# # Moving part of the early projections and the first block's second top-k half into the first expert block, with the matching retiming on the SP, PE, ACT and vector queues

A Trainium2 kernel in raw Bass, reviewed for correctness before it was run.

## The reference

~~~python
import jax, jax.numpy as jnp
from jax import lax
import numpy as np
D_MODEL = 1024
BATCH = 1
SEQ = 1024
DEPTH = 1
DEC_BATCH = 8
DEC_SEQ = 1
PAST_LEN = 1024
PAGE_SIZE = 128
D_MIX = D_MODEL
RET_HEADS = 4
RET_DK = 128
RET_DV = 128
RET_QK_WIDTH = RET_HEADS * RET_DK
RET_WIDTH = RET_HEADS * RET_DV
RET_CHUNK = 128
ROPE_BASE = 10000.0
SWA_Q_HEADS = 8
SWA_KV_HEADS = 2
SWA_HD = 64
SWA_GROUP = SWA_Q_HEADS // SWA_KV_HEADS
SWA_WIDTH = SWA_Q_HEADS * SWA_HD
SWA_KV_WIDTH = SWA_KV_HEADS * SWA_HD
WINDOW = 128
SWA_BLOCK = WINDOW
IN_WIDTHS = (RET_QK_WIDTH, RET_QK_WIDTH, RET_WIDTH, RET_WIDTH, SWA_WIDTH, SWA_KV_WIDTH, SWA_KV_WIDTH)
D_IN = sum(IN_WIDTHS)
IN_SPLITS = tuple(int(v) for v in np.cumsum(IN_WIDTHS)[:-1])
PEER_HEADS = 8
PEER_N_KEYS = 128
PEER_N_EXPERTS = PEER_N_KEYS * PEER_N_KEYS
PEER_D_QUERY = 256
PEER_D_HALF = PEER_D_QUERY // 2
PEER_TOPK = 16
PEER_BLOCK = 128
RMS_EPS = 1e-6
kernel_name = "hymba_retention_swa_sink_peer_step"
def rms_norm(x, g):
    xf = x.astype(jnp.float32)
    y = xf * lax.rsqrt(jnp.mean(xf * xf, axis=-1, keepdims=True) + RMS_EPS)
    return (y * g.astype(jnp.float32)).astype(x.dtype)
def rotate_pairs(x, pos):
    half = x.shape[-1] // 2
    inv = 1.0 / (ROPE_BASE ** jnp.linspace(0.0, 1.0, half, dtype=jnp.float32))
    ang = pos.astype(jnp.float32)[:, None] * inv[None, :]
    cos = jnp.cos(ang)[:, None, :].astype(x.dtype)
    sin = jnp.sin(ang)[:, None, :].astype(x.dtype)
    xr = x.reshape(*x.shape[:-1], half, 2)
    x1, x2 = xr[..., 0], xr[..., 1]
    return jnp.stack([x1 * cos - x2 * sin, x1 * sin + x2 * cos], axis=-1).reshape(x.shape)
def project_in(xn, w_in, pos):
    b, l, _ = xn.shape
    qr, kr, vr, gr, qs, ks, vs = jnp.split(xn @ w_in, IN_SPLITS, axis=-1)
    qr = rotate_pairs(qr.reshape(b, l, RET_HEADS, RET_DK), pos)
    kr = rotate_pairs(kr.reshape(b, l, RET_HEADS, RET_DK), pos) * (RET_DK ** -0.5)
    vr = vr.reshape(b, l, RET_HEADS, RET_DV)
    qs = qs.reshape(b, l, SWA_Q_HEADS, SWA_HD)
    ks = ks.reshape(b, l, SWA_KV_HEADS, SWA_HD)
    vs = vs.reshape(b, l, SWA_KV_HEADS, SWA_HD)
    return qr, kr, vr, gr, qs, ks, vs
def ret_log_decay():
    return jnp.log(1.0 - 2.0 ** (-5.0 - jnp.arange(RET_HEADS, dtype=jnp.float32)))
def retention_chunk(q, k, v, state):
    L = q.shape[1]
    lg = ret_log_decay()
    t = jnp.arange(L, dtype=jnp.float32)
    diff = t[:, None] - t[None, :]
    causal = diff >= 0
    dmask = jnp.where(causal[None], jnp.exp(jnp.where(causal, diff, 0.0)[None] * lg[:, None, None]), 0.0)
    scores = jnp.einsum('blhd,bmhd->bhlm', q, k) * dmask.astype(q.dtype)[None]
    o = jnp.einsum('bhlm,bmhe->blhe', scores, v)
    q_decay = jnp.exp((t + 1.0)[:, None] * lg[None, :]).astype(q.dtype)
    o = o + jnp.einsum('blhd,bhde->blhe', q, state) * q_decay[None, :, :, None]
    k_decay = jnp.exp((L - 1.0 - t)[:, None] * lg[None, :]).astype(q.dtype)
    new_state = (state * jnp.exp(L * lg).astype(q.dtype)[None, :, None, None]
                 + jnp.einsum('blhd,blhe->bhde', k * k_decay[None, :, :, None], v))
    return o, new_state
def retention_prompt(q, k, v):
    b, s = q.shape[0], q.shape[1]
    nc = s // RET_CHUNK
    to_chunks = lambda a: jnp.moveaxis(a.reshape(b, nc, RET_CHUNK, *a.shape[2:]), 1, 0)
    s0 = jnp.zeros((b, RET_HEADS, RET_DK, RET_DV), v.dtype)
    def step(st, qkv):
        o, st = retention_chunk(qkv[0], qkv[1], qkv[2], st)
        return st, o
    s_final, o = lax.scan(step, s0, (to_chunks(q), to_chunks(k), to_chunks(v)))
    return jnp.moveaxis(o, 0, 1).reshape(b, s, RET_HEADS, RET_DV), s_final
def retention_output(o, g):
    of = o.astype(jnp.float32)
    of = of * lax.rsqrt(jnp.mean(of * of, axis=-1, keepdims=True) + RMS_EPS)
    o = of.astype(o.dtype).reshape(*o.shape[:2], RET_WIDTH)
    return o * jax.nn.silu(g)
def sink_attention(q, k, v, q_pos, k_pos, sinks):
    qg = q.reshape(*q.shape[:-2], SWA_KV_HEADS, SWA_GROUP, SWA_HD)
    s = jnp.einsum('...qkgd,...skd->...kgqs', qg, k).astype(jnp.float32) * (SWA_HD ** -0.5)
    rel = q_pos[..., :, None] - k_pos[..., None, :]
    mask = (rel >= 0) & (rel < WINDOW) & (k_pos[..., None, :] >= 0)
    s = jnp.where(mask[..., None, None, :, :], s, -jnp.inf)
    sink = sinks.astype(jnp.float32).reshape(SWA_KV_HEADS, SWA_GROUP, 1, 1)
    m = jnp.maximum(jnp.max(s, axis=-1, keepdims=True), sink)
    p = jnp.exp(s - m)
    p = p / (jnp.sum(p, axis=-1, keepdims=True) + jnp.exp(sink - m))
    o = jnp.einsum('...kgqs,...skd->...qkgd', p.astype(v.dtype), v)
    return o.reshape(*q.shape[:-2], SWA_WIDTH)
def swa_prompt(q, k, v, sinks):
    b, s = q.shape[0], q.shape[1]
    nb = s // SWA_BLOCK
    qb = q.reshape(b, nb, SWA_BLOCK, SWA_Q_HEADS, SWA_HD)
    kb = k.reshape(b, nb, SWA_BLOCK, SWA_KV_HEADS, SWA_HD)
    vb = v.reshape(b, nb, SWA_BLOCK, SWA_KV_HEADS, SWA_HD)
    prev = lambda a: jnp.concatenate([jnp.zeros_like(a[:, :1]), a[:, :-1]], axis=1)
    kk = jnp.concatenate([prev(kb), kb], axis=2)
    vv = jnp.concatenate([prev(vb), vb], axis=2)
    pos_b = jnp.arange(s, dtype=jnp.int32).reshape(nb, SWA_BLOCK)
    k_pos = jnp.concatenate([pos_b - SWA_BLOCK, pos_b], axis=1)
    o = sink_attention(qb, kk, vv, pos_b, k_pos, sinks)
    return o.reshape(b, s, SWA_WIDTH)
def peer_block(xt, peer_w_q, peer_sub_keys, peer_u, peer_v):
    t = xt.shape[0]
    q = (xt @ peer_w_q).reshape(t, PEER_HEADS, 2, PEER_D_HALF)
    s = jnp.einsum('thcd,hcnd->thcn', q, peer_sub_keys).astype(jnp.float32)
    sv, si = lax.top_k(s, PEER_TOPK)
    cand = sv[..., 0, :, None] + sv[..., 1, None, :]
    cand_idx = si[..., 0, :, None] * PEER_N_KEYS + si[..., 1, None, :]
    best, sel = lax.top_k(cand.reshape(t, PEER_HEADS, PEER_TOPK * PEER_TOPK), PEER_TOPK)
    idx = jnp.take_along_axis(cand_idx.reshape(t, PEER_HEADS, PEER_TOPK * PEER_TOPK), sel, axis=-1)
    gates = jax.nn.softmax(best, axis=-1).astype(xt.dtype)
    h = jnp.einsum('thkd,td->thk', peer_u[idx], xt)
    a = jax.nn.gelu(h, approximate=False) * gates
    return jnp.einsum('thk,thkd->td', a, peer_v[idx])
def peer_ffn(x, peer_w_q, peer_sub_keys, peer_u, peer_v):
    shape = x.shape
    xt = x.reshape(-1, shape[-1])
    t = xt.shape[0]
    nb = -(-t // PEER_BLOCK)
    xt = jnp.pad(xt, ((0, nb * PEER_BLOCK - t), (0, 0))).reshape(nb, PEER_BLOCK, shape[-1])
    out = lax.map(lambda xb: peer_block(xb, peer_w_q, peer_sub_keys, peer_u, peer_v), xt)
    return out.reshape(-1, shape[-1])[:t].reshape(shape)
def finish_layer(x, o_ret, g_ret, o_swa, w_out, norm2_g, peer_w_q, peer_sub_keys, peer_u, peer_v, final_g):
    h = x + jnp.concatenate([retention_output(o_ret, g_ret), o_swa], axis=-1) @ w_out
    h = h + peer_ffn(rms_norm(h, norm2_g), peer_w_q, peer_sub_keys, peer_u, peer_v)
    return rms_norm(h, final_g)
def setup_inputs(seed: int = 0) -> dict:
    key = jax.random.key(seed)
    ks = jax.random.split(key, 15)
    f = jnp.float32
    nrm = lambda k, shp, sc: jax.random.normal(k, shp, f) * sc
    return {
        "x_prompt": nrm(ks[0], (BATCH, SEQ, D_MODEL), 1.0),
        "x_sample": nrm(ks[1], (DEC_BATCH, DEC_SEQ, D_MODEL), 1.0),
        "state_ret": nrm(ks[2], (DEC_BATCH, RET_HEADS, RET_DK, RET_DV), 1.0),
        "cache_swa_k": nrm(ks[3], (DEC_BATCH, WINDOW, SWA_KV_HEADS, SWA_HD), 1.0),
        "cache_swa_v": nrm(ks[4], (DEC_BATCH, WINDOW, SWA_KV_HEADS, SWA_HD), 1.0),
        "norm1_g": 1.0 + nrm(ks[5], (D_MODEL,), 0.02),
        "w_in": nrm(ks[6], (D_MODEL, D_IN), D_MODEL ** -0.5),
        "swa_sinks": nrm(ks[7], (SWA_Q_HEADS,), 0.5),
        "w_out": nrm(ks[8], (D_MIX, D_MODEL), D_MIX ** -0.5),
        "norm2_g": 1.0 + nrm(ks[9], (D_MODEL,), 0.02),
        "peer_w_q": nrm(ks[10], (D_MODEL, PEER_HEADS * PEER_D_QUERY), D_MODEL ** -0.5),
        "peer_sub_keys": nrm(ks[11], (PEER_HEADS, 2, PEER_N_KEYS, PEER_D_HALF), PEER_D_HALF ** -0.5),
        "peer_u": nrm(ks[12], (PEER_N_EXPERTS, D_MODEL), D_MODEL ** -0.5),
        "peer_v": nrm(ks[13], (PEER_N_EXPERTS, D_MODEL), PEER_HEADS ** -0.5),
        "final_g": 1.0 + nrm(ks[14], (D_MODEL,), 0.02),
    }
def reference(x_prompt, x_sample, state_ret, cache_swa_k, cache_swa_v, norm1_g, w_in, swa_sinks,
              w_out, norm2_g, peer_w_q, peer_sub_keys, peer_u, peer_v, final_g):
    y_p = x_prompt
    y_s = x_sample
    for _ in range(DEPTH):
        s_len = y_p.shape[1]
        pos_p = jnp.arange(s_len, dtype=jnp.int32)
        qr, kr, vr, gr, qs, ks, vs = project_in(rms_norm(y_p, norm1_g), w_in, pos_p)
        o_ret, state_ret_p = retention_prompt(qr, kr, vr)
        o_swa = swa_prompt(qs, ks, vs, swa_sinks)
        swa_k_p = ks[:, -WINDOW:]
        swa_v_p = vs[:, -WINDOW:]
        y_p = finish_layer(y_p, o_ret, gr, o_swa, w_out, norm2_g, peer_w_q, peer_sub_keys,
                           peer_u, peer_v, final_g)
        d_len = y_s.shape[1]
        pos_s = PAST_LEN + jnp.arange(d_len, dtype=jnp.int32)
        qr, kr, vr, gr, qs, ks, vs = project_in(rms_norm(y_s, norm1_g), w_in, pos_s)
        o_ret, state_ret_s = retention_chunk(qr, kr, vr, state_ret.astype(vr.dtype))
        kk = jnp.concatenate([cache_swa_k.astype(ks.dtype), ks], axis=1)
        vv = jnp.concatenate([cache_swa_v.astype(vs.dtype), vs], axis=1)
        k_pos = jnp.concatenate([PAST_LEN - WINDOW + jnp.arange(WINDOW, dtype=jnp.int32), pos_s])
        o_swa = sink_attention(qs, kk, vv, pos_s, k_pos, swa_sinks)
        swa_k_s = kk[:, -WINDOW:]
        swa_v_s = vv[:, -WINDOW:]
        y_s = finish_layer(y_s, o_ret, gr, o_swa, w_out, norm2_g, peer_w_q, peer_sub_keys,
                           peer_u, peer_v, final_g)
    return (y_p, y_s, state_ret_p, swa_k_p, swa_v_p, state_ret_s, swa_k_s, swa_v_s)
_drawn_inputs = setup_inputs
def setup_inputs(seed=0):
    import zlib
    import numpy as np
    out = dict(_drawn_inputs(seed))
    spreads = {}
    factors = {'swa_sinks': 30.469, 'final_g': 8.122}
    for name, (base, spread) in spreads.items():
        noise = np.random.default_rng([zlib.crc32(name.encode()), seed]).standard_normal(out[name].shape)
        drawn = base * np.exp(spread * noise) if base else spread * noise
        out[name] = __import__('jax').numpy.asarray(drawn.astype(out[name].dtype))
    for name, factor in factors.items():
        out[name] = (out[name] * factor).astype(out[name].dtype)
    return out
~~~

## The kernel before

This version passed the check below.

Parts that the change does not touch are left out, as marked.

~~~python
from contextlib import ExitStack
import numpy as np
import concourse.bass as bass
from concourse import mybir
F32 = mybir.dt.float32
U32 = mybir.dt.uint32
ALU = mybir.AluOpType
ACT = mybir.ActivationFunctionType
AX = mybir.AxisListType.X
P = 128
D = 1024
KC = D // P
SEQ = 1024
NB = SEQ // P
NS = 8
NTOK = SEQ + NS
SPAD = 32
RH, HD = 4, 128
QH, KVH, SD = 8, 2, 64
GRP = QH // KVH
D_IN = 4 * RH * HD + QH * SD + 2 * KVH * SD
C_Q, C_K, C_V, C_G = 0, 512, 1024, 1536
C_QS, C_KS, C_VS = 2048, 2560, 2688
C_MIX = C_G
PH, TK, NK = 8, 16, 128
NHC = 2 * PH
NSC = NHC * NK
SLOTS = PH * TK
HALF = SLOTS // 2
RING = 8
ROWW = 2 * D
HP = P // 2
PAIRS = SLOTS // 2
HPAIRS = PAIRS // 2
EDGE = 4
TICKS = SLOTS
ROUNDS = SLOTS // RING
NCH = 8
CW = D_IN // NCH
BANKS = 4
STG = 4
TILES = NB + 1
LCH = 16
LW = D_IN // LCH
LATE_TILES = [(1,)] * LCH + [(2, 3)] * LCH + [(4, 5, 6, 7, NB)] * LCH
PIECES = [(l, l % LCH, n) for l, tiles in enumerate(LATE_TILES) for n in tiles]
FIRST_OF = {l: min(q for q, piece in enumerate(PIECES) if piece[0] == l) for l in range(3 * LCH)}
LAST_OF = {l: max(q for q, piece in enumerate(PIECES) if piece[0] == l) for l in range(3 * LCH)}
FIRST_TILE = LAST_OF[LCH - 1] + 1
EARLY = LAST_OF[2 * LCH - 1] + 1
AHEAD = EARLY - 20
SKEW = 12
HALFWAY = LAST_OF[2 * LCH + LCH // 2 - 1] + 1
EPS = 1e-6
K_SCALE = HD ** -0.5
S_SCALE = SD ** -0.5
LOG_DECAY = np.log(1.0 - 2.0 ** (-5.0 - np.arange(RH)))
STEP_DECAY = [float(v) for v in np.exp(LOG_DECAY)]
BLOCK_DECAY = [float(v) for v in np.exp(P * LOG_DECAY)]
MASKED = -1e30
TAKEN = -3.0e38
class Steps:
    def __init__(self, eng, sem):
        self.eng, self.sem, self.n = eng, sem, 0
    def did(self, ins):
        self.n += 1
        ins.then_inc(self.sem, 1)
    def sync(self):
        self.eng.wait_ge(self.sem, self.n)
END = 1 << 30
def key_tick(done):
    if done < 16:
        return 12 + done * 28 // 16
    if done < 24:
        return 55 + (done - 16) * 6 // 8
    return 71 if done < 2 * NHC else END
GAP_TICKS = [74, 76, *range(95, TICKS, 2), *range(TICKS + 1, TICKS + 24, 2), TICKS + 27]
def late_tick(q):
    if q < EARLY:
        return 1 + (q - AHEAD) * 2
    gap, at = divmod(q - EARLY, HALFWAY - EARLY)
    chunk, tile = divmod(at, 5)
    return gap * TICKS + GAP_TICKS[chunk * 4 + min(tile, 3)]
def advance(steps, due, now):
    while due <= now:
        due = next(steps, END)
    return due
def hold(eng, sem, count):
    eng.wait_ge(sem, count)
    eng.nop(nofuse=True)
def build(nc, A, out):
    ctx = ExitStack()
    with ctx:
        def sb(name, shape, dt=F32):
            return ctx.enter_context(nc.sbuf_tensor(name, shape, dt))
        def sem(name):
            return ctx.enter_context(nc.semaphore(name))
# ... lines 98 to 124 left out
        ps = ctx.enter_context(nc.psum_tensor("ps", [P, 8, 512], F32))
        acc = ps[:, 0:2, :].rearrange("p a b -> p (a b)")
        quarter = [ps[g * SPAD:g * SPAD + NS, 0, 0:256] for g in range(4)]
        F = [ps[:, 2 + i, :] for i in range(6)]
        SA, SB = F[5], F[4]
        def heads_of(j):
            return (F[0], F[1]) if j == 0 else (F[2], F[3])
        def FF(a, b):
            return ps[:, 2 + a:2 + b, :].rearrange("p a b -> p (a b)")
# ... lines 134 to 189 left out
        def token_rows(n):
            return NS if n == NB else P
        def of_tile(tiles, n, k):
            return tiles[:, n * D + k * P:n * D + (k + 1) * P]
        def of_sample(tiles, k):
            return tiles[:, 4 * D + k * SPAD:4 * D + (k + 1) * SPAD]
        def tokens_T(n, k):
            if n == 0:
                return xT_first[:, k * P:(k + 1) * P]
            if n < 4:
                return xT_early[:, (n - 1) * D + k * P:(n - 1) * D + (k + 1) * P]
            return of_sample(xT_kept, k)[:, 0:NS] if n == NB else of_tile(xT_kept, n - 4, k)
        def late_T(n, k):
            return tokens_T(n, k) if n < 4 else of_tile(xT_late, n - 4, k)
        def late_w(l):
            if l < 2 * LCH:
                return w_early[l % 3], ld_late[l % 3], l // 3 + 1
            return w_late[l % 2], ld_late[l % 2], 2 * LCH // 3 + 1 + (l - 2 * LCH) // 2 + 1
        def late_stage(q):
            return (stg_early if q < EARLY else stg_late)[q % STG]
        ld_first, ld_const, ld_skT = sem("ld_first"), sem("ld_const"), sem("ld_skT")
        ld_g1, ld_xT_first, ld_xT_kept, ld_xT_early = sem("ld_g1"), sem("ld_xT_first"), sem("ld_xT_kept"), sem("ld_xT_early")
# ... lines 212 to 217 left out
        st_xT, ld_xT, ret_taken = sem("st_xT"), sem("ld_xT"), sem("ret_taken")
        keyw_mm, keyw_out = sem("keyw_mm"), sem("keyw_out")
        root_in, root_out = sem("root_in"), sem("root_out")
        counted, rstd_ready, xT_ready = sem("counted"), sem("rstd_ready"), sem("xT_ready")
# ... lines 222 to 250 left out
        proj_d = nc.dram_tensor("proj_scratch", [NTOK, D_IN], F32).ap()
        xT_d = nc.dram_tensor("xT_scratch", [P, 4 * D + KC * SPAD], F32).ap()
        quarters_d = nc.dram_tensor("quarters_scratch", [P, D_IN], F32).ap()
# ... lines 254 to 257 left out
        N_CONST = 9 + NS
# ... lines 259 to 262 left out
        def _(sp):
            def load_x(n):
                if n >= 5:
                    sp.wait_ge(counted, {5: 2, 6: 3, 7: 6, 8: 7}[n])
                src = x_s if n == NB else x_p[n * P:(n + 1) * P, :]
                sp.dma_start(token_places[place_of[n]][0:token_rows(n), :], src).then_inc(ld_x[place_of[n]], 16)
            def load_w(c):
# ... lines 270 to 273 left out
            def load_wqT(n):
                if n < 4:
                    sp.wait_ge(pj_mm, NCH - 1 + n // 2)
                else:
                    sp.wait_ge(keyw_mm, 2 * (n - 4) + 2)
                sp.dma_start(wqT[n % 4], A["wqT"][n]).then_inc(ld_wq[n % 4], 16)
            def load_late(l):
                if 2 <= l < 2 * LCH:
                    sp.wait_ge(pj_mm, NCH + (LAST_OF[l - 3] + 1 if l > 2 else 0))
                elif l >= 2 * LCH and l % (LCH // 2) >= 2:
                    sp.wait_ge(pj_mm, NCH + LAST_OF[l - 2] + 1)
                buf, landed, _ = late_w(l)
                sp.dma_start(buf, A["w_in"][l % LCH]).then_inc(landed, 16)
            def store_late(q):
                _, c, n = PIECES[q]
                rows_d = quarters_d if n == NB else proj_d[n * P:(n + 1) * P, :]
                sp.wait_ge(pj_out, NCH + q + 1)
                sp.dma_start(rows_d[:, c * LW:(c + 1) * LW], late_stage(q)).then_inc(st_pj[q % STG], 16)
# ... lines 292 to 294 left out
            def late_loads():
                for l in range(LCH + 3, 2 * LCH):
                    if LAST_OF[l - 3] >= AHEAD:
                        yield late_tick(LAST_OF[l - 3]) + 1
                        load_late(l)
                for part_ in range(2):
                    l0 = 2 * LCH + part_ * LCH // 2
                    yield late_tick(FIRST_OF[l0]) - 5
                    sp.wait_ge(o_mm, 2 * part_ + 4)
                    sp.dma_start(xT_late, xT_d).then_inc(ld_xT, 16)
                    for l in range(l0, l0 + LCH // 2):
                        if l > l0 + 1:
                            yield late_tick(LAST_OF[l - 2]) + 1
                        load_late(l)
            def late_stores():
                for q in range(AHEAD, len(PIECES)):
                    yield late_tick(q) + 6
                    store_late(q)
            def sample():
                yield SAMPLE_AT
                sp.wait_ge(o_mm, 8)
                late_stored(len(PIECES))
                sp.dma_start(quarters, quarters_d).then_inc(sm["quarters"], 16)
                sp.dma_start(ropes[0:NS, :], A["c_rope"][SEQ:NTOK, :]).then_inc(sm["columns"], 16)
                sp.dma_start(kw, A["cache_swa_k"]).then_inc(sm["kw"], 16)
                yield SAMPLE_AT + 9
                sp.wait_ge(sm["merged"], 3)
                sp.dma_start(proj_d[SEQ:NTOK, C_KS:D_IN], projs[0:NS, C_KS:D_IN]).then_inc(sm["own_kv"], 16)
                sp.dma_start(vw, A["cache_swa_v"]).then_inc(sm["vw"], 16)
# ... lines 324 to 347 left out
                sp.dma_start(out[5], st_s).then_inc(st_state, 16)
            def move_picks(b, half):
                sp.wait_ge(topk_done, b * 2 + (half + 1))
                sp.dma_start(stage[HP:P, half, 0], moving[0:HP, half]).then_inc(moved[half], 16)
                sp.dma_start(stage[0:HP, half, 1], moving[HP:P, half]).then_inc(moved[half], 16)
            def load_columns(b):
                late_stored({1: FIRST_TILE, 2: EARLY, 3: EARLY}.get(b, len(PIECES)))
                sp.dma_start(proj[:], proj_d[b * P:(b + 1) * P, :]).then_inc(ld_proj, 16)
                sp.dma_start(rope, A["c_rope"][b * P:(b + 1) * P, :]).then_inc(ld_proj, 16)
# ... lines 357 to 359 left out
            def load_wo(b):
                if b == 1:
                    sp.wait_ge(pj_mm, NCH + EARLY)
                    late_stored(EARLY)
                elif b == 2:
                    sp.wait_ge(pj_mm, NCH + HALFWAY)
                    late_stored(HALFWAY)
                elif b == 3:
                    sp.wait_ge(pj_mm, NCH + len(PIECES))
                    late_stored(len(PIECES))
                else:
                    sp.wait_ge(st_state, 16)
                sp.dma_start(wof, A["w_out"]).then_inc(ld_wo, 16)
# ... lines 373 to 416 left out
            for dst, src in ((g2b, A["norm2_g"]), (gfb, A["final_g"])):
                sp.dma_start(dst[:], rows_of(src, D)).then_inc(ld_gains, 16)
            load_residual(0)
            for n in range(12, NHC):
                load_wqT(n)
            for n in range(7, TILES):
                load_x(n)
            for q in range(AHEAD):
                l = PIECES[q][0]
                if q == LAST_OF[l] and l + 3 < 2 * LCH:
                    load_late(l + 3)
                store_late(q)
                if q == 8:
                    move_picks(0, 0)
                elif q == 19:
                    move_picks(0, 1)
                    load_columns(1)
            loads_, stores_, sample_ = late_loads(), late_stores(), sample()
            due = [next(loads_), next(stores_), next(sample_)]
            def late(b, tick):
                for now in range(b * TICKS + tick + 1):
                    due[0] = advance(loads_, due[0], now)
                    due[1] = advance(stores_, due[1], now)
                    due[2] = advance(sample_, due[2], now)
            for b in range(NB):
                if b:
                    late(b, 6)
                    store_y(b - 1)
                    late(b, 2 + SKEW)
                    move_picks(b, 1)
                if b == NB - 1:
                    break
                if b:
                    load_columns(b + 1)
                late(b, 36 + SKEW)
                if b < 4:
                    load_wo(b + 1)
                late(b, 40 + SKEW)
                load_residual(b + 1)
                late(b, 104 + SKEW)
                move_picks(b + 1, 0)
            sp.wait_ge(st_y, 16 * NB)
            sp.wait_ge(residual_in, NB)
            sp.dma_start(h[0:NS, :], x_s).then_inc(ld_res, 16)
            sp.wait_ge(mixs_ready, NB)
            sp.dma_start(out[2][0].rearrange("h d e -> d h e"), state[:]).then_inc(st_misc, 16)
# ... lines 463 to 471 left out
        def _(pool):
            def fetch(r, experts):
                nc.gpsimd.indirect_dma_start(row[r], None, A["peer_uv"],
                                             bass.IndirectOffsetOnAxis(ap=experts, axis=0)
                                             ).then_inc(ld_row[r], 16)
            hold(pool, keyw_mm, 2 * NHC)
            hold(pool, o_mm, 2)
            for b in range(NB):
# ... lines 480 to 491 left out
        def _(pe):
# ... lines 493 to 507 left out
            def project_late(q):
# ... lines 509 to 512 left out
                if q == FIRST_OF[l]:
                    if q in (EARLY, HALFWAY):
                        pe.wait_ge(ld_xT, 16 if q == EARLY else 32)
                    pe.wait_ge(landed, 16 * count)
                if q >= 2:
# ... lines 518 to 521 left out
                for k in range(KC):
                    if n == NB:
                        group = k % 4
                        mm = nc.tensor.matmul(o[group * SPAD:(group + 1) * SPAD, :], of_sample(xT_late, k), w[:, k, :],
                                              start=(k < 4), stop=(k >= 4), skip_group_check=True)
                    else:
                        mm = nc.tensor.matmul(o, late_T(n, k), w[:, k, :], start=(k == 0), stop=(k == KC - 1))
                mm.then_inc(pj_mm, 1)
                late_done[0] = q + 1
            def late_pieces():
                for q in range(AHEAD, len(PIECES)):
                    yield late_tick(q)
                    project_late(q)
            def key_weights():
                pe.wait_ge(ld_skT, 16)
                for n in range(NHC):
                    pe.wait_ge(ld_wq[n % 4], 16 * (n // 4 + 1))
                    for half in range(2):
                        pe.wait_ge(keyw_out, 2 * n + half + 1)
                        for k in range(4):
                            mm = nc.tensor.matmul(acc[:, (half * 4 + k) * P:(half * 4 + k + 1) * P],
# ... lines 543 to 546 left out
            sq = sT[:, 64:96].rearrange("p (i s) -> p i s", i=GRP)
            def sample():
                yield SAMPLE_AT + 4
                pe.wait_ge(sm["quarters"], 16)
# ... lines 551 to 631 left out
            def mixing(b):
# ... lines 633 to 656 left out
                if 1 <= b < 4:
                    pe.wait_ge(pj_out, NCH + late_done[0])
                elif b == 4:
                    pe.wait_ge(sm["vb_used"], NS)
                for hh in range(RH):
# ... lines 662 to 706 left out
            def picking(b, rows, at):
# ... lines 708 to 710 left out
                if b == 0:
                    pe.wait_ge(ld_wo_first, 16)
                else:
                    pe.wait_ge(ld_wo, 16 * min(b, 4))
                weights = wo_first if b == 0 else wo
                for n in range(2):
                    for k in range(KC):
                        lhsT = xT[:, k * P:(k + 1) * P] if rows == P else mixTs[:, k * NS:(k + 1) * NS]
                        mm = nc.tensor.matmul(F[2 + n][0:rows, :], lhsT, weights[:, k, n * 512:(n + 1) * 512],
                                              start=(k == 0), stop=(k == KC - 1))
                        if k % 2 and k < KC - 1:
                            yield at + n * 5 + k * 5 // 8 + 1
                    mm.then_inc(o_mm, 1)
                    if n == 0:
                        yield at + 5
                yield at + 18
                pe.wait_ge(x2_ready, b + 1)
                for k in range(KC):
                    t = T(FF(0, 2)[:, k * P:k * P + rows], x2[0:rows, k * P:(k + 1) * P], rows)
                t.then_inc(x2T_mm, 1)
                for n in range(4):
                    yield at + 21 + n * 4
                    if n == 0:
                        pe.wait_ge(x2T_out, b + 1)
                    if b == 0 and n == 2:
                        pe.wait_ge(keyw_out, 2 * NHC + 2)
                    for k in range(KC):
                        mm = nc.tensor.matmul(F[n][0:rows, :], xT[:, k * P:k * P + rows],
                                              keyw[:, k, n * 512:(n + 1) * 512],
                                              start=(k == 0), stop=(k == KC - 1))
                        if k % 2 and k < KC - 1:
                            yield at + 21 + n * 4 + k // 2 + 1
                    mm.then_inc(sc_mm, 1)
                if rows == P:
                    yield at + 44
                    pe.wait_ge(sc_out, b * 2 + 1)
                    for n in range(2):
                        for side in range(2):
# ... lines 749 to 751 left out
            def front(b):
                yield from mixing(b)
                yield from picking(b, P, PICK_AT)
            def fronts():
                for b in range(1, NB):
                    for tick in front(b):
                        yield (b - 1) * TICKS + SKEW + tick
                for tick in picking(NB, NS, LAST_AT):
                    yield (NB - 1) * TICKS + tick
            def add_residual(b):
                for n in range(2):
# ... lines 763 to 787 left out
            pe.wait_ge(pj_out, NCH)
            steps, keys = front(0), key_weights()
            due, key_due = next(steps), key_tick(0)
            for tick in range(TICKS):
                due = advance(steps, due, tick)
                key_due = advance(keys, key_due, tick)
            for q in range(AHEAD):
                project_late(q)
            pe.wait_ge(keyw_out, 2 * NHC + 2)
            pieces, sample_, steps = late_pieces(), sample(), fronts()
            late_due, sample_due, due = next(pieces), next(sample_), next(steps)
            for b in range(NB):
                if b:
                    pe.wait_ge(acc_out, b)
                add_residual(b)
                for p in range(PAIRS):
                    tick = 2 * p + 1
                    add_pair(b, p)
                    due = advance(steps, due, b * TICKS + tick)
                    late_due = advance(pieces, late_due, b * TICKS + tick)
                    sample_due = advance(sample_, sample_due, b * TICKS + tick)
                    if b == NB - 1 and p == SPREAD_PAIR:
                        due = advance(steps, due, NB * TICKS)
                        spread_samples()
            pe.wait_ge(acc_out, NB)
# ... lines 813 to 824 left out
        def _(act):
# ... lines 826 to 837 left out
            def late_out(q):
                act.wait_ge(pj_mm, NCH + q + 1)
                if q >= STG:
                    act.nop(nofuse=True)
                    act.wait_ge(st_pj[q % STG], 16 * (q // STG))
                if q == 0:
                    act.nop(nofuse=True)
                    hold(act, rstd_ready, 2)
                n = PIECES[q][2]
                scale = {} if n == NB else {"scale": tok_root[:, n:n + 1]}
                copy(late_stage(q), F[4 + q % 2][:, 0:LW], **scale).then_inc(pj_out, 1)
            def late_pieces():
                for q in range(AHEAD, len(PIECES)):
                    yield late_tick(q) + 4
                    late_out(q)
            def key_weights():
                for n in range(NHC):
                    for half in range(2):
                        act.wait_ge(keyw_mm, 2 * n + half + 1)
                        copy(keyw[:, half * 4:half * 4 + 4, n * NK:(n + 1) * NK],
                             acc[:, half * 512:(half + 1) * 512].rearrange("p (k n) -> p k n", k=4)
                             ).then_inc(keyw_out, 1)
                        yield key_tick(2 * n + half + 1)
            def sample():
                for n in range(3):
                    yield SAMPLE_AT + 6 + 2 * n
# ... lines 864 to 940 left out
            def picking(b, rows, at):
                yield at + 15
                root(hs2[0:rows, :])
                yield at + 20
                act.wait_ge(x2T_mm, b + 1)
                src, dst = FF(0, 2), xT
                if rows < P:
                    src = src.rearrange("p (k t) -> p k t", k=KC)[:, :, 0:rows]
                    dst = dst.rearrange("p (k t) -> p k t", k=KC)[:, :, 0:rows]
                copy(dst, src).then_inc(x2T_out, 1)
                if b == 0:
                    yield at + 25
                    root(tok_root[:, 1:TILES])
                for half in range(2):
                    yield at + 31 + half * 8
                    act.wait_ge(sc_mm, b * 4 + (2 * half + 2))
                    copy(proj[0:rows, half * D:(half + 1) * D], FF(2 * half, 2 + 2 * half)[0:rows, :]
                         ).then_inc(sc_out, 1)
                for half in range(2):
                    yield at + TOPK_AT + 19 + half * HALF_TICKS
                    act.wait_ge(best_shift, b * 2 + (half + 1))
                    part_ = gates[0:rows, half * HALF:(half + 1) * HALF]
                    nc.scalar.activation(part_, part_, ACT.Exp).then_inc(best_exp, 1)
            def front(b):
                yield from mixing(b)
                yield from picking(b, P, PICK_AT)
            def fronts():
                for b in range(1, NB):
                    for tick in front(b):
                        yield (b - 1) * TICKS + SKEW + tick
                for tick in picking(NB, NS, LAST_AT):
                    yield (NB - 1) * TICKS + tick
            def take_gates(b, half):
                act.wait_ge(moved[half], b * 32 + 32)
                copy(gateg[:, half], stage[:, half, :, 1]).then_inc(gates_taken, 1)
                act.wait_ge(gates_taken, b * 2 + (half + 1))
                act.nop(nofuse=True)
            def gate_diagonals(p):
                for side in range(2):
# ... lines 980 to 1002 left out
            root(tok_root[:, 0:1])
            hold(act, rstd_ready, 1)
            for c in range(NCH):
                first_out(c)
            steps, keys = front(0), key_weights()
            due, key_due = next(steps), key_tick(0)
            for tick in range(88):
                due = advance(steps, due, tick)
                key_due = advance(keys, key_due, tick)
            for q in range(AHEAD):
                late_out(q)
                due = advance(steps, due, 83 + q * 5 // 2)
            pieces, sample_, steps = late_pieces(), sample(), fronts()
            late_due, sample_due, due = next(pieces), next(sample_), next(steps)
            for b in range(NB):
                begin(b)
                if b:
                    sum_out(b - 1)
                for p in range(PAIRS):
                    tick = 2 * p + 1
                    weigh(b, p)
                    if b and p == 1:
                        root(fs2)
                    due = advance(steps, due, b * TICKS + tick)
                    late_due = advance(pieces, late_due, b * TICKS + tick)
                    sample_due = advance(sample_, sample_due, b * TICKS + tick)
                    if b == NB - 1 and p == SPREAD_PAIR:
                        due = advance(steps, due, NB * TICKS)
            act.wait_ge(sm["rowsx"], 1)
            act.nop(nofuse=True)
# ... lines 1033 to 1040 left out
        def _(v):
# ... lines 1042 to 1054 left out
            tell(used, RING)
            tell(keyw_out, 2)
            sample_roots = Steps(v, sm["root_out"])
            def root_begin(o, i, scale, into=root_in):
# ... lines 1059 to 1064 left out
            def root(o, i, scale):
                root_begin(o, i, scale)
                root_end(o)
            def whole(steps):
                return advance(steps, 0, TICKS)
            def gain(tokens_):
                across = tokens_.shape[1] // KC
# ... lines 1072 to 1117 left out
            def rotate(rows, pj, rp, temp):
# ... lines 1119 to 1133 left out
                me.sync()
            def gated_norm(rows, pj, o, sq, silu, sums, root_, silu_sem, count, done, at=0, between=(), into=root_in, of=roots):
                ov = o.rearrange("p (h e) -> p h e", h=RH)
                me.did(tt(sq, o, o, ALU.mult))
# ... lines 1138 to 1142 left out
                yield at + 2
                yield from between
                yield at + 5
                root_end(root_[0:rows, :], of)
# ... lines 1147 to 1151 left out
                me.sync()
                tt(pj[0:rows, C_MIX:C_MIX + 512], o, silu, ALU.mult).then_inc(done, 1)
            def sample():
                yield SAMPLE_AT + 12
                v.wait_ge(sm["columns"], 16)
# ... lines 1157 to 1195 left out
                me.sync()
                yield from gated_norm(NS, projs, o_s, prod, projs[0:NS, C_G:C_G + 512], ssqs, rstds, sm["silu_out"], 1,
                                      sm["mixr"], SAMPLE_AT + 63, (), sm["root_in"], sample_roots)
                for s in range(NS):
# ... lines 1200 to 1208 left out
            def mixing(b, mask):
# ... lines 1210 to 1215 left out
                else:
# ... lines 1217 to 1219 left out
                    v.nop(nofuse=True)
                yield from rotate(P, proj, rope, work)
                tell(roped)
                yield 11
# ... lines 1224 to 1240 left out
                if not first:
                    v.wait_ge(residual_in, b)
                    v.nop(nofuse=True)
                yield from sliding(b, 0, mask)
                yield 23
                v.wait_ge(ret_mm, b + 1)
                me.did(tt(o, o, F[0], ALU.add))
                me.sync()
                tell(ret_taken)
                yield from gated_norm(P, proj, o, xT[:, 512:1024], x2[:, 0:512], ssq, rstd, silu_ready, b + 1,
                                      mixr_ready, 24, sliding(b, 1, mask))
                yield 38
# ... lines 1253 to 1264 left out
            def sliding(b, j, mask):
# ... lines 1266 to 1280 left out
                ts(nmx[:, of], mx[:, of], -1.0, None, ALU.mult).then_inc(sw_nmax, 1)
            sc3 = proj[:, 0:NSC].rearrange("p (c n) -> p c n", c=NHC)
            cand8 = proj[:, 0:NSC].rearrange("p (h c) -> p h c", h=PH)
            HH = PH // 2
# ... lines 1285 to 1289 left out
            def rank(js, group, rowsof, v16, i16, at):
                for r8 in range(2):
                    first = r8 * 6 * len(js) // (2 * group)
                    for j in js:
                        if j and j % (2 * group) == 0:
                            yield at + first + j // (2 * group)
                        me.did(nc.vector.max(v16(j)[:, r8 * 8:r8 * 8 + 8], rowsof(j)))
# ... lines 1297 to 1299 left out
                    for j in js:
                        if j and j % group == 0:
                            yield at + first + j // group
                        me.did(nc.vector.max_index(i16(j)[:, r8 * 8:r8 * 8 + 8], v16(j)[:, r8 * 8:r8 * 8 + 8],
# ... lines 1304 to 1313 left out
            def rank_halves(b, half, rows, at):
                hold(v, sc_out, b * 2 + (half + 1))
                v3 = vals[0:rows].rearrange("p (c k) -> p c k", k=TK)
                i3 = inds.bitcast(U32)[0:rows].rearrange("p (c k) -> p c k", k=TK)
                yield from rank(range(PH), 4, lambda j: sc3[0:rows, half * PH + j, :], lambda j: v3[:, j, :],
                                lambda j: i3[:, j, :], at)
                yield at + 10
# ... lines 1321 to 1327 left out
            def choose(b, half, rows, at):
                b3 = best[0:rows].rearrange("p (h k) -> p h k", h=HH)
                pu = posn.bitcast(U32)[0:rows]
                p3 = pu.rearrange("p (h k) -> p h k", h=HH)
                yield from rank(range(HH), 2, lambda j: cand8[0:rows, half * HH + j, :], lambda j: b3[:, j, :],
                                lambda j: p3[:, j, :], at)
                abu = ab.bitcast(U32)[0:rows]
# ... lines 1335 to 1387 left out
            def picking(b, rows, at):
# ... lines 1389 to 1403 left out
                root_end(hs2[0:rows, :])
                stt(xv, hv, hs2[0:rows, :], g2b[0:rows, :], ALU.mult, ALU.mult).then_inc(x2_ready, 1)
                for half in range(2):
                    begin = at + TOPK_AT + half * HALF_TICKS
                    yield begin
                    yield from rank_halves(b, half, rows, begin)
                    yield begin + 11
                    yield from choose(b, half, rows, begin + 11)
                    yield from number(b, half, rows, begin + 19)
            def front(b, mask):
                yield from mixing(b, mask)
                yield from picking(b, P, PICK_AT)
            def fronts():
                for b in range(1, NB):
                    for tick in front(b, wmask[:]):
                        yield (b - 1) * TICKS + SKEW + tick
                for tick in picking(NB, NS, LAST_AT):
                    yield (NB - 1) * TICKS + tick
            def take_over(b):
                if b:
                    v.wait_ge(dots, b * PAIRS)
                    v.nop(nofuse=True)
                v.wait_ge(x2_swapped, b + 1)
                me.did(nc.vector.tensor_copy(xlo[0:HP, :], x2[0:HP, :]))
                me.did(nc.vector.tensor_copy(xhi[HP:P, :], x2[HP:P, :]))
# ... lines 1429 to 1437 left out
                if unit % 2:
                    ins.then_inc(dots, 1)
            def block_out_begin(b):
                v.wait_ge(acc_out, b + 1)
                me.did(stt(x2, xT, 1.0, xT, ALU.mult, ALU.mult, accum_out=fs1))
                me.sync()
                root_begin(fs2, fs1, 1.0 / D)
            def block_out_end():
                root_end(fs2)
                stt(xT, xT, fs2, gfb[:], ALU.mult, ALU.mult).then_inc(y_ready, 1)
            steps, tokens_ = front(0, mask0), tokens()
            due, token_due = next(steps), next(tokens_)
            for tick in range(TICKS):
                due = advance(steps, due, tick)
                token_due = advance(tokens_, token_due, tick)
            due = advance(steps, due, TICKS)
            sample_, steps = sample(), fronts()
            sample_due, due = next(sample_), next(steps)
            for b in range(NB):
                take_over(b)
                for unit in range(SLOTS):
                    expert_dot(b, unit)
                    if b and unit == 3:
                        block_out_begin(b - 1)
                    elif b and unit == 5:
                        block_out_end()
                    due = advance(steps, due, b * TICKS + unit)
                    sample_due = advance(sample_, sample_due, b * TICKS + unit)
                    if b == NB - 1 and unit == 2 * SPREAD_PAIR:
                        due = advance(steps, due, NB * TICKS)
                        v.wait_ge(topk_done, NB * 2 + 2)
                        nc.vector.tensor_copy(xT[0:NS, 0:P], numbers[0:NS, :]).then_inc(sm["spread"], 1)
                    if b == NB - 1 and unit == 2 * SPREAD_PAIR + 8:
                        v.wait_ge(sm["rowsx"], 1)
                        pick = qsT[:, P:2 * P]
# ... lines 1473 to 1502 left out
            for g in range(4):
                me.did(nc.vector.tensor_copy(ys[:, g * 256:(g + 1) * 256], quarter[g]))
            me.sync()
            me.did(stt(row_u[0][0:NS, :], ys, 1.0, ys, ALU.mult, ALU.mult, accum_out=fs1[0:NS, :]))
            me.sync()
            root(fs2[0:NS, :], fs1[0:NS, :], 1.0 / D)
            stt(ys, ys, fs2[0:NS, :], gfb[0:NS, :], ALU.mult, ALU.mult).then_inc(y_ready, 1)
SAMPLE_AT = 2 * TICKS + 55 + SKEW
PICK_AT = 45
TOPK_AT = 34
HALF_TICKS = 25
LAST_AT = 10
SPREAD_PAIR = 48
_INS = ["x_prompt", "x_sample", "state_ret", "cache_swa_k", "cache_swa_v", "norm1_g", "swa_sinks", "w_out",
        "norm2_g", "final_g"]
_OUTS = [(1, SEQ, D), (NS, 1, D), (1, RH, HD, HD), (1, P, KVH, SD), (1, P, KVH, SD), (HD, NS, RH, HD),
         (P, NS, KVH * SD), (P, NS, KVH * SD)]
def constants():
    f = np.float32
    half = HD // 2
    inv = (f(1.0) / (f(10000.0) ** np.linspace(0.0, 1.0, half, dtype=f))).astype(f)
    pos = np.concatenate([np.arange(SEQ), np.full(NS, SEQ)]).astype(f)
    ang = (pos[:, None] * inv[None, :]).astype(f).astype(np.float64)
    cos, sin = np.cos(ang), np.sin(ang)
    t = np.arange(P)
# ... lines 1528 to 1532 left out
    pick = np.tile(t[:, None] % TK == np.arange(TK)[None, :], (1, PH))
    out = {
        "c_rope": np.concatenate([cos, sin, cos * K_SCALE, sin * K_SCALE], 1),
        "c_ident": np.eye(P),
        "c_fold": np.tile(np.eye(HP), (2, 1)),
# ... lines 1538 to 1540 left out
        "c_iota": np.tile(np.arange(TK), (P, 1)),
# ... lines 1542 to 1549 left out
def kernel(**inputs):
    import concourse.bacc as _bacc
    from concourse.bass_utils import run_bass_kernel_spmd as _run
    nc = _bacc.Bacc("TRN2", target_bir_lowering=False, num_devices=1, dynamic_dma_scratch_size=8192)
    arrays = {n: np.ascontiguousarray(inputs[n]) for n in _INS}
# ... lines 1555 to 1563 left out
    arrays["w_out"] = np.ascontiguousarray(np.asarray(inputs["w_out"]).reshape(KC, P, D).transpose(1, 0, 2).reshape(P, KC * D))
    arrays["wqT"] = np.ascontiguousarray(np.asarray(inputs["peer_w_q"]).reshape(D, NHC, NK).transpose(1, 2, 0))
    arrays["sub_keysT"] = np.ascontiguousarray(
        np.asarray(inputs["peer_sub_keys"]).transpose(3, 0, 1, 2).reshape(NK, NSC))
# ... lines 1568 to 1573 left out
    args = {n: nc.dram_tensor("in_" + n, a.shape, mybir.dt.from_np(a.dtype), kind="ExternalInput").ap()
            for n, a in arrays.items()}
    outs = [nc.dram_tensor(f"out_{i}", shape, F32, kind="ExternalOutput").ap() for i, shape in enumerate(_OUTS)]
# ... lines 1577 to 1583 left out
~~~

## The change

The prologue before the first expert block is shortened. Only 14 of the 48 early projection pieces now run ahead of the main loop. The rest are spread over the first block's ticks at a denser rate, with their evacuations and stores moved closer behind. The second top-k half of block 0 runs inside that block through `carried`, since the experts of the first half are enough to start on. The key-weight waits are also split so that score group 2 need not wait for all the key weights.

~~~diff
--- before.py
+++ after.py
@@ -47,9 +47,9 @@
 FIRST_OF = {l: min(q for q, piece in enumerate(PIECES) if piece[0] == l) for l in range(3 * LCH)}
 LAST_OF = {l: max(q for q, piece in enumerate(PIECES) if piece[0] == l) for l in range(3 * LCH)}
 FIRST_TILE = LAST_OF[LCH - 1] + 1
 EARLY = LAST_OF[2 * LCH - 1] + 1
-AHEAD = EARLY - 20
+AHEAD = 14
 SKEW = 12
 HALFWAY = LAST_OF[2 * LCH + LCH // 2 - 1] + 1
 EPS = 1e-6
 K_SCALE = HD ** -0.5
@@ -72,16 +72,20 @@
     if done < 16:
         return 12 + done * 28 // 16
     if done < 24:
         return 55 + (done - 16) * 6 // 8
-    return 71 if done < 2 * NHC else END
+    return 73 if done < 2 * NHC else END
 GAP_TICKS = [74, 76, *range(95, TICKS, 2), *range(TICKS + 1, TICKS + 24, 2), TICKS + 27]
 def late_tick(q):
     if q < EARLY:
-        return 1 + (q - AHEAD) * 2
+        return 1 + (q - AHEAD) * 4 // 3
     gap, at = divmod(q - EARLY, HALFWAY - EARLY)
     chunk, tile = divmod(at, 5)
     return gap * TICKS + GAP_TICKS[chunk * 4 + min(tile, 3)]
+def carried(steps, due):
+    while due < END:
+        yield (due - SECOND_AT) // 2
+        due = next(steps, END)
 def advance(steps, due, now):
     while due <= now:
         due = next(steps, END)
     return due
@@ -307,9 +311,9 @@
                             yield late_tick(LAST_OF[l - 2]) + 1
                         load_late(l)
             def late_stores():
                 for q in range(AHEAD, len(PIECES)):
-                    yield late_tick(q) + 6
+                    yield late_tick(q) + (3 if q < EARLY else 6)
                     store_late(q)
             def sample():
                 yield SAMPLE_AT
                 sp.wait_ge(o_mm, 8)
@@ -425,13 +429,10 @@
                 l = PIECES[q][0]
                 if q == LAST_OF[l] and l + 3 < 2 * LCH:
                     load_late(l + 3)
                 store_late(q)
-                if q == 8:
+                if q == 7:
                     move_picks(0, 0)
-                elif q == 19:
-                    move_picks(0, 1)
-                    load_columns(1)
             loads_, stores_, sample_ = late_loads(), late_stores(), sample()
             due = [next(loads_), next(stores_), next(sample_)]
             def late(b, tick):
                 for now in range(b * TICKS + tick + 1):
@@ -441,14 +442,13 @@
             for b in range(NB):
                 if b:
                     late(b, 6)
                     store_y(b - 1)
-                    late(b, 2 + SKEW)
-                    move_picks(b, 1)
+                late(b, 2 + SKEW)
+                move_picks(b, 1)
                 if b == NB - 1:
                     break
-                if b:
-                    load_columns(b + 1)
+                load_columns(b + 1)
                 late(b, 36 + SKEW)
                 if b < 4:
                     load_wo(b + 1)
                 late(b, 40 + SKEW)
@@ -731,10 +731,10 @@
                 for n in range(4):
                     yield at + 21 + n * 4
                     if n == 0:
                         pe.wait_ge(x2T_out, b + 1)
-                    if b == 0 and n == 2:
-                        pe.wait_ge(keyw_out, 2 * NHC + 2)
+                    if b == 0 and n >= 2:
+                        pe.wait_ge(keyw_out, (2 * NHC if n == 3 else 24) + 2)
                     for k in range(KC):
                         mm = nc.tensor.matmul(F[n][0:rows, :], xT[:, k * P:k * P + rows],
                                               keyw[:, k, n * 512:(n + 1) * 512],
                                               start=(k == 0), stop=(k == KC - 1))
@@ -847,9 +847,9 @@
                 scale = {} if n == NB else {"scale": tok_root[:, n:n + 1]}
                 copy(late_stage(q), F[4 + q % 2][:, 0:LW], **scale).then_inc(pj_out, 1)
             def late_pieces():
                 for q in range(AHEAD, len(PIECES)):
-                    yield late_tick(q) + 4
+                    yield late_tick(q) + (2 if q < EARLY else 4)
                     late_out(q)
             def key_weights():
                 for n in range(NHC):
                     for half in range(2):
@@ -951,9 +951,9 @@
                 if b == 0:
                     yield at + 25
                     root(tok_root[:, 1:TILES])
                 for half in range(2):
-                    yield at + 31 + half * 8
+                    yield at + 31 + half * 8 if b else at + 28 + half * 11
                     act.wait_ge(sc_mm, b * 4 + (2 * half + 2))
                     copy(proj[0:rows, half * D:(half + 1) * D], FF(2 * half, 2 + 2 * half)[0:rows, :]
                          ).then_inc(sc_out, 1)
                 for half in range(2):
@@ -963,9 +963,10 @@
                     nc.scalar.activation(part_, part_, ACT.Exp).then_inc(best_exp, 1)
             def front(b):
                 yield from mixing(b)
                 yield from picking(b, P, PICK_AT)
-            def fronts():
+            def fronts(second):
+                yield from second
                 for b in range(1, NB):
                     for tick in front(b):
                         yield (b - 1) * TICKS + SKEW + tick
                 for tick in picking(NB, NS, LAST_AT):
@@ -1011,9 +1012,9 @@
                 key_due = advance(keys, key_due, tick)
             for q in range(AHEAD):
                 late_out(q)
                 due = advance(steps, due, 83 + q * 5 // 2)
-            pieces, sample_, steps = late_pieces(), sample(), fronts()
+            pieces, sample_, steps = late_pieces(), sample(), fronts(carried(steps, due))
             late_due, sample_due, due = next(pieces), next(sample_), next(steps)
             for b in range(NB):
                 begin(b)
                 if b:
@@ -1412,9 +1413,10 @@
                     yield from number(b, half, rows, begin + 19)
             def front(b, mask):
                 yield from mixing(b, mask)
                 yield from picking(b, P, PICK_AT)
-            def fronts():
+            def fronts(second):
+                yield from second
                 for b in range(1, NB):
                     for tick in front(b, wmask[:]):
                         yield (b - 1) * TICKS + SKEW + tick
                 for tick in picking(NB, NS, LAST_AT):
@@ -1446,13 +1448,12 @@
                 root_end(fs2)
                 stt(xT, xT, fs2, gfb[:], ALU.mult, ALU.mult).then_inc(y_ready, 1)
             steps, tokens_ = front(0, mask0), tokens()
             due, token_due = next(steps), next(tokens_)
-            for tick in range(TICKS):
+            for tick in range(SECOND_AT):
                 due = advance(steps, due, tick)
                 token_due = advance(tokens_, token_due, tick)
-            due = advance(steps, due, TICKS)
-            sample_, steps = sample(), fronts()
+            sample_, steps = sample(), fronts(carried(steps, due))
             sample_due, due = next(sample_), next(steps)
             for b in range(NB):
                 take_over(b)
                 for unit in range(SLOTS):
@@ -1511,8 +1512,9 @@
 PICK_AT = 45
 TOPK_AT = 34
 HALF_TICKS = 25
 LAST_AT = 10
+SECOND_AT = PICK_AT + TOPK_AT + HALF_TICKS
 SPREAD_PAIR = 48
 _INS = ["x_prompt", "x_sample", "state_ret", "cache_swa_k", "cache_swa_v", "norm1_g", "swa_sinks", "w_out",
         "norm2_g", "final_g"]
 _OUTS = [(1, SEQ, D), (NS, 1, D), (1, RH, HD, HD), (1, P, KVH, SD), (1, P, KVH, SD), (HD, NS, RH, HD),
~~~

## The check

The check is the build for the chip, then a run in the instruction-level simulator with its race detector on. The run must end, and the outputs must be finite and agree with the reference within bounds. The ways it can end:

A. it passes
B. a data race: two accesses to the same memory (SBUF, PSUM or DRAM) that nothing orders, a PSUM bank conflict among them
C. a semaphore race: a wait that different increments can meet, or an increment or clear that is not ordered with a wait and can change what the wait sees
D. deadlock or hang: instructions wait on each other for ever, whether the build finds the cycle, the simulator stops, or the run times out
E. NaN or inf turns up in an output or on the way
F. wrong values: finite, but they differ from the reference by more than the check allows
G. a read of memory that was never written or still holds another tile's data, or an access out of bounds
H. the build refuses the kernel: no space, an operand or instruction that the hardware rules do not allow, or a check of the builder such as low-precision accumulation
I. the chip stops the program with an error

## The review, before the run

**Constants.** `LCH` is 16. Pieces q = 0..15 use weight chunks l = 0..15, one piece each. Pieces q = 16..47 use l = 16..31, two pieces each. So `FIRST_TILE` = 16, `EARLY` = 48, and `AHEAD` goes from 28 to 14. `SECOND_AT` = 45 + 34 + 25 = 104.

**Early weight loads, the least trusted place.** Three buffers `w_early[l % 3]` rotate, counted by `ld_late[l % 3]`. PE waits `pe.wait_ge(landed, 16 * count)` with `count = l // 3 + 1`, so every l must be loaded exactly once. Two pieces of SP code share this work:
- The prologue loop `for q in range(AHEAD)` issues `load_late(l + 3)` when `q == LAST_OF[l]`.
- `late_loads` continues with `for l in range(LCH + 3, 2 * LCH)`, filtered by `LAST_OF[l - 3] >= AHEAD`.

Before, the prologue covered l = 0..21 and so loaded 3..24. The generator's filter then kept 25..31, which gives full cover.

After, the prologue covers q = 0..13 and loads 3..16. The generator starts at 19, and its filter passes everything (`LAST_OF[16]` = 17 ≥ 14), so it loads 19..31. The loads of chunks 17 and 18 belong to q = 14 and q = 15, and neither path issues them. The first three chunks come from code not shown. That code cannot also load 17 and 18, because the old version's counts would then be off.

**Consequence in numbers.**
- Chunk 16 is loaded, so q = 16 and q = 17 run and `pj_mm` reaches 8 + 18 = 26.
- q = 18 is the first piece of chunk 17 and falls due at tick 1 + 16 // 3 = 6 of block 0. PE waits for `ld_late[2]` ≥ 96.
- Loads 2, 5, 8, 11 and 14 give only 80.
- The next increment on that semaphore is chunk 20. SP first executes `sp.wait_ge(pj_mm, NCH + LAST_OF[l - 3] + 1)`, which is 8 + 20 = 28.
- PE must finish q = 18 and q = 19 to reach 28, so PE waits on SP and SP waits on PE.
- ACT then stops on `pj_mm` in `late_out(18)`, and the other queues follow. Nothing else writes `ld_late[2]`.

**Key weights.** Score group 2 reads chunks 8..11, which need 24 copies, and `keyw_out` starts at 2. The wait of 26 is exact, and group 3's wait of 34 covers the rest. Groups 0 and 1 are covered by the waits already made in `key_weights`.

At tick 73 PE finishes group 1 before it issues the remaining key steps. ACT's copy at `at + 28` = 73 therefore gets `sc_mm` = 2 without a cycle.

**Second top-k half.** v leaves its prologue with `due` = 104, which `carried` maps to tick 0. ACT stops with the exponential at 123, because its last prologue advance reaches 83 + 32 = 115. `carried` maps that to tick 9, and v's `number` step at 123 also maps to 9. Later blocks already run this half across the block boundary at 12 + 123 − 128 = 7, so running it after `take_over` is an existing pattern.

**First half.** SP's `move_picks(0, 0)` comes after store 7. ACT's first exponential (98) is reached at q = 6, so it is in time.

**SP order in block 0.** `move_picks(0, 1)` and `load_columns(1)` now follow `late(0, 14)`. That is after v's read of `proj` for the second half and after the stores of pieces 14 and 15. The order is sound if SP gets there, but SP blocks at tick 8 on chunk 20.

**Staging.** `late_out` waits `st_pj[q % STG]` at 16 * (q // 4), and stores wait `pj_out`. The tighter offsets (+2, +3) change issue order only.

**Remaining doubt.** `tokens_` is advanced only to tick 103 now, and its yields are not shown. A step left behind would also starve a wait. Early pieces now run to tick 45 instead of 39, beside block 1's use of `SB`. Both lie outside or after the stall above.

Shapes, dtypes and numerics are unchanged.

Chances: A 3%, B 4%, C 1%, D 88%, E 0.5%, F 1.5%, G 1%, H 0.5%, I 0.5%.

Forecast: D

## The result

The version deadlocked.

~~~text
DeadlockException: Deadlock detected!
simulate(): machine quiescent with 10 timeline(s) still parked — deadlock:
  core 0 I-11771: parked on SemWait { wait: SyncWait { sync_type: semaphore, id: 135, ant_name: Some("pj_mm"), wait_mode: sem_ge_imm, wait_value: Some(27), wait_reg: None }, receive_overhead_ns: 4 }
  core 0 I-16696: parked on SemWait { wait: SyncWait { sync_type: semaphore, id: 184, ant_name: Some("ld_row0"), wait_mode: sem_ge_imm, wait_value: Some(48), wait_reg: None }, receive_overhead_ns: 7 }
  core 0 I-16698: parked on DeviceAcquire { device: Engine { engine: DVE, component: WAIT_STAGE }, role: OTHER, parts: DeviceParts { mask: 65535, mode: 0 } }
  core 0 I-16700: parked on DeviceAcquire { device: Engine { engine: DVE, component: WAIT_STAGE }, role: OTHER, parts: DeviceParts { mask: 65535, mode: 0 } }
  core 0 I-16702: parked on DeviceAcquire { device: Engine { engine: DVE, component: WAIT_STAGE }, role: OTHER, parts: DeviceParts { mask: 65535, mode: 0 } }
  core 0 I-16704: parked on DeviceAcquire { device: Engine { engine: DVE, component: WAIT_STAGE }, role: OTHER, parts: DeviceParts { mask: 65535, mode: 0 } }
  core 0 I-16706: parked on DeviceAcquire { device: Engine { engine: DVE, component: WAIT_STAGE }, role: OTHER, parts: DeviceParts { mask: 65535, mode: 0 } }
  core 0 I-216: parked on SemWait { wait: SyncWait { sync_type: semaphore, id: 135, ant_name: Some("pj_mm"), wait_mode: sem_ge_imm, wait_value: Some(28), wait_reg: None }, receive_overhead_ns: 0 }
  core 0 I-6544: parked on SemWait { wait: SyncWait { sync_type: semaphore, id: 122, ant_name: Some("ld_late2"), wait_mode: sem_ge_imm, wait_value: Some(96), wait_reg: None }, receive_overhead_ns: 12 }
  core 0 I-761: parked on SemWait { wait: SyncWait { sync_type: semaphore, id: 195, ant_name: Some("used"), wait_mode: sem_ge_imm, wait_value: Some(17), wait_reg: None }, receive_overhead_ns: 8 }
  Core 0: PE waits for SP, SP waits for PE.
  Core 0: PE is stuck at I-6544 (EventSemaphore, just before kernel.py:528): ld_late2 (Sem122) is 80 and must be >= 96. SP I-216 (DMACopy, kernel.py:290) would add 16, but SP is stuck at it; 3 more instructions would add to it.
  Core 0: SP is stuck at I-216 (DMACopy, kernel.py:290): pj_mm (Sem135) is 26 and must be >= 28. PE I-6552 (Matmult, kernel.py:528) would add 1, but comes 8 instructions after I-6544, where PE is stuck; 109 more instructions would add to it.
[cut]
~~~

## The repair

A later version passed the same check. Against the failing version:

~~~diff
--- before.py
+++ after.py
@@ -291,19 +291,19 @@
             def store_late(q):
                 _, c, n = PIECES[q]
                 rows_d = quarters_d if n == NB else proj_d[n * P:(n + 1) * P, :]
                 sp.wait_ge(pj_out, NCH + q + 1)
                 sp.dma_start(rows_d[:, c * LW:(c + 1) * LW], late_stage(q)).then_inc(st_pj[q % STG], 16)
             def late_stored(count):
                 for i in range(STG):
                     sp.wait_ge(st_pj[i], 16 * count // STG)
             def late_loads():
-                for l in range(LCH + 3, 2 * LCH):
+                for l in range(3, 2 * LCH):
                     if LAST_OF[l - 3] >= AHEAD:
                         yield late_tick(LAST_OF[l - 3]) + 1
                         load_late(l)
                 for part_ in range(2):
                     l0 = 2 * LCH + part_ * LCH // 2
                     yield late_tick(FIRST_OF[l0]) - 5
                     sp.wait_ge(o_mm, 2 * part_ + 4)
                     sp.dma_start(xT_late, xT_d).then_inc(ld_xT, 16)
                     for l in range(l0, l0 + LCH // 2):
~~~

## Why

**Where the cover breaks.** The early projections read weight chunks l = 0..31 through three buffers, `w_early[l % 3]`, each with its own counter `ld_late[l % 3]`. PE waits `pe.wait_ge(landed, 16 * count)` with `count = l // 3 + 1`, so every chunk must be loaded. Two stretches of SP code issue the loads from chunk 3 on.

- The prologue `for q in range(AHEAD)` calls `load_late(l + 3)` at the last piece of each chunk.
- The generator `late_loads` runs `for l in range(LCH + 3, 2 * LCH)` under `if LAST_OF[l - 3] >= AHEAD:`.

With `AHEAD` = 28 the prologue loads 3..24 and the filter admits 25..31. The range start of 19 then excludes nothing that the filter admits. It stays harmless down to `AHEAD` = 16.

`AHEAD = 14` takes the prologue down to chunks 3..16. The filter would admit 17 and up, but the range starts at 19. Chunks 17 and 18 are never loaded.

**How the message comes about.** In code order:

1. SP's generator issues chunk 19, whose wait is `pj_mm` ≥ 8 + 18 = 26. It then reaches chunk 20 and waits for `pj_mm` ≥ 8 + 20 = 28, because chunk 20 reuses the buffer of chunk 17 (pieces 18 and 19).
2. PE finishes pieces 14..17, so `pj_mm` is 26. At piece 18, the first of chunk 17, it waits for `ld_late[2]` ≥ 96. Chunks 2, 5, 8, 11 and 14 have given 5 * 16 = 80.

SP is the only source of the missing 16, and its next load on that counter is chunk 20, where it is stuck. PE is the only source of the two missing `pj_mm` increments, and they come after its own wait. Each waits for the other.

The tool's counts agree. "3 more instructions would add to it" are chunks 23, 26 and 29. Pieces 18..127 give 110 increments of `pj_mm`, which are I-6552 and the "109 more".

ACT's wait for 27 is `late_out(18)`: 8 + 18 + 1. The waits on `ld_row0` and `used` are other parked timelines. The text does not spell out their link to the cycle, and the code of those waits is left out above.

**The repair.** The one changed line is `for l in range(3, 2 * LCH):`. The filter alone now sets the start: `LAST_OF[14]` = 14 ≥ 14 admits l = 17, and `LAST_OF[13]` = 13 rejects l = 16. The generator loads 17..31 and the prologue 3..16, each chunk once.

Chunk 17 falls due at SP tick `late_tick(14) + 1` = 2 and waits for `pj_mm` ≥ 23. Chunk 18 falls due at tick 3 and waits for 24. PE's piece 18 falls due at tick 6. This is a cure: the missing loads are issued, and no wait is removed or weakened.

The whole change is the same in the version that passed: `AHEAD = 14`, `carried`, `SECOND_AT`, the tick offsets, the split key-weight waits and the moved `move_picks` and `load_columns`. None of it but `AHEAD = 14` brought on this failure, and with the one line mended all of it passed the check.

**Not settled.** Chunk 18 has the same gap: `ld_late[0]` would stand at 96 against a need of 112. PE never got that far, so a repair of chunk 17 alone was not run.

## On a chip

The kernel would very probably hang on a chip as well, since the two waits come from the kernel's own code and every instruction left to raise either counter stands at or behind one of them. The Trainium skill's page "Debugging Trainium Hangs" lists an unsatisfiable set of semaphore waits as a cause of kernel hangs and describes the execution timeout that follows. This rests on the code and that page; no chip run is shown.

## The review in hindsight

The review was right in letter and in cause. The deciding step was to list the chunks that each stretch of SP code issues under the old and the new `AHEAD`: 3..24 with 25..31 before, 3..16 with 19..31 after. It did not take the filter's presence as proof of cover.

It then closed the obvious way out. It argued that code left out above could not supply 17 and 18, since the old counts would not fit. The reported value of 80 on `ld_late2` bears this out for chunk 17; the text shows no count for chunk 18's semaphore.

It also carried the numbers through to 96 against 80 and 28 against 26, and to ACT's stop in `late_out(18)`. The four counts appear in the tool's text, and so does a parked wait for 27 on `pj_mm`, which is the wait of `late_out(18)`.

Its remaining doubts, `tokens_` being advanced only to tick 103 and the longer run of early pieces beside block 1, are closed by the repaired version, which keeps both and passed. There is no real flaw to name.

## What to carry to other kernels

When a constant moves the split between a prologue and the loop that takes over, list the items each side issues under the new value and check that every item appears exactly once. A range start that the filter made redundant at the old value can become the binding limit at the new one. For each semaphore, count the increments issued before a wait and find the next instruction that would add to it. If the count is short, no other queue adds to it, and that instruction itself waits for work placed after the first wait, the two queues deadlock.
